# A change to a kernel

A Trainium2 kernel in Tile. Each change is traced through the code before it is run; then its result is given, and at the end why.

## The inputs

From the reference program:

~~~python
D_MODEL = 2048
BATCH = 1
SEQ = 512
DEPTH = 1
MIX_WIDTH = D_MODEL
CONV_WIDTH = MIX_WIDTH // 2
CONV_GROUP = 128
CONV_KSIZE = 3
HEAD_DIM = 128
N_HEADS = (MIX_WIDTH - CONV_WIDTH) // HEAD_DIM
N_KV = 2
GROUP_R = N_HEADS // N_KV
ATTN_WIDTH = N_HEADS * HEAD_DIM
KV_WIDTH = N_KV * HEAD_DIM
CMP_BLOCK = 32
CMP_STRIDE = 16
CMP_HIDDEN = 2 * HEAD_DIM
SEL_BLOCK = 64
SEL_TOP_N = 16
WINDOW = 512
Q_BLOCK = 128
ROPE_THETA = 10000.0
D_FF = -(-8 * D_MODEL // (3 * 256)) * 256
IN_WIDTH = 3 * CONV_WIDTH + ATTN_WIDTH + 6 * KV_WIDTH + 3 * N_HEADS
EPS = 1e-6
NEG_INF = -1e30
FORCE_BONUS = 1e4
kernel_name = 'hymba_conv_nsa_adaln_block'
_drawn_inputs = setup_inputs
def setup_inputs(seed: int = 0) -> dict:
    key = jax.random.key(seed)
    ks = jax.random.split(key, 24)
    f32 = jnp.float32
    L = DEPTH
    def nrm(k, shape, s):
        return jax.random.normal(k, shape, f32) * s
    def gain(k, shape):
        return 1.0 + 0.02 * jax.random.normal(k, shape, f32)
    return {
        'x': nrm(ks[0], (BATCH, SEQ, D_MODEL), 1.0),
        'c': nrm(ks[1], (BATCH, D_MODEL), 1.0),
        'positions': jnp.broadcast_to(jnp.arange(SEQ, dtype=jnp.int32), (BATCH, SEQ)),
        'ada_w': nrm(ks[2], (L, D_MODEL, 6 * D_MODEL), 0.5 * D_MODEL ** -0.5),
        'ada_b': nrm(ks[3], (L, 6 * D_MODEL), 0.01),
        'norm_mix': gain(ks[4], (L, D_MODEL)),
        'norm_ffn': gain(ks[5], (L, D_MODEL)),
        'w_in': nrm(ks[6], (L, D_MODEL, IN_WIDTH), D_MODEL ** -0.5),
        'conv_w': nrm(ks[7], (L, CONV_KSIZE, CONV_WIDTH), CONV_KSIZE ** -0.5),
        'cmp_pe_k': nrm(ks[8], (L, CMP_BLOCK, HEAD_DIM), 0.1),
        'cmp_k_w1': nrm(ks[9], (L, CMP_BLOCK, HEAD_DIM, CMP_HIDDEN), (CMP_BLOCK * HEAD_DIM) ** -0.5),
        'cmp_k_b1': nrm(ks[10], (L, CMP_HIDDEN), 0.01),
        'cmp_k_w2': nrm(ks[11], (L, CMP_HIDDEN, HEAD_DIM), CMP_HIDDEN ** -0.5),
        'cmp_pe_v': nrm(ks[12], (L, CMP_BLOCK, HEAD_DIM), 0.1),
        'cmp_v_w1': nrm(ks[13], (L, CMP_BLOCK, HEAD_DIM, CMP_HIDDEN), (CMP_BLOCK * HEAD_DIM) ** -0.5),
        'cmp_v_b1': nrm(ks[14], (L, CMP_HIDDEN), 0.01),
        'cmp_v_w2': nrm(ks[15], (L, CMP_HIDDEN, HEAD_DIM), CMP_HIDDEN ** -0.5),
        'q_norm': gain(ks[16], (L, HEAD_DIM)),
        'k_norm': gain(ks[17], (L, 3, HEAD_DIM)),
        'out_norm_conv': gain(ks[18], (L, CONV_WIDTH)),
        'out_norm_attn': gain(ks[19], (L, ATTN_WIDTH)),
        'w_out': nrm(ks[20], (L, MIX_WIDTH, D_MODEL), MIX_WIDTH ** -0.5),
        'ffn_w1': nrm(ks[21], (L, D_MODEL, D_FF), D_MODEL ** -0.5),
        'ffn_w3': nrm(ks[22], (L, D_MODEL, D_FF), D_MODEL ** -0.5),
        'ffn_w2': nrm(ks[23], (L, D_FF, D_MODEL), D_FF ** -0.5),
    }
def setup_inputs(seed=0):
    import zlib
    import numpy as np
    out = dict(_drawn_inputs(seed))
    spreads = {}
    factors = {'ada_b': 3.836,
     'norm_mix': 7.184,
     'norm_ffn': 8.0,
     'cmp_pe_k': 8.0,
     'cmp_k_b1': 8.0,
     'cmp_pe_v': 3.921,
     'cmp_v_b1': 64.0,
     'q_norm': 8.0,
     'k_norm': 8.0,
     'out_norm_conv': 24.874,
     'out_norm_attn': 24.633}
    for name, (base, spread) in spreads.items():
        noise = np.random.default_rng([zlib.crc32(name.encode()), seed]).standard_normal(out[name].shape)
        drawn = base * np.exp(spread * noise) if base else spread * noise
        out[name] = __import__('jax').numpy.asarray(drawn.astype(out[name].dtype))
    for name, factor in factors.items():
        out[name] = (out[name] * factor).astype(out[name].dtype)
    return out
~~~

## The kernel

This version passes the check below. Parts that the changes do not touch are left out, as marked.

~~~python
from contextlib import ExitStack
import numpy as np
import concourse.bass as bass
import concourse.tile as tile
from concourse import mybir
from concourse._compat import with_exitstack
F32 = mybir.dt.float32
F32R = mybir.dt.float32r
I32 = mybir.dt.int32
AF = mybir.ActivationFunctionType
ALU = mybir.AluOpType
AX = mybir.AxisListType.X
PSUM = bass.MemoryType.PSUM
P = 128
D = 2048
S = 512
NT = S // P
KC = D // P
HD = 128
NH = 8
NKV = 2
R = NH // NKV
FF = 5632
IN_W = 5656
CMP_BLOCK = 32
CMP_STRIDE = 16
NC_ = (S - CMP_BLOCK) // CMP_STRIDE + 1
NP_ = NKV * NC_
EPS = 1e-6
# ... lines 30 to 36 stand in the diff
ROUND = 1.5 * 2.0 ** 23
PI_IN = 3.1415925
def shape_constants():
    q = np.arange(P)
    ident = np.eye(P, dtype=np.float32)
    causal = np.where(q[None, :] <= q[:, None], 0.0, NEG).astype(np.float32)
    t = np.arange(NT)[None, :, None] * P + q[:, None, None]
    end = np.arange(32)[None, None, :] * CMP_STRIDE + CMP_BLOCK - 1
    seen = (end <= t) & (np.arange(32)[None, None, :] < NC_)
    c01 = seen.astype(np.float32).reshape(P, NT * 32)
    cadd = np.where(seen, 0.0, NEG).astype(np.float32).reshape(P, NT * 32)
    half = np.arange(0, HD, 2, dtype=np.float32) / np.float32(HD)
    inv = (1.0 / (np.float32(10000.0) ** half)).astype(np.float32)
    inv = np.broadcast_to(inv, (P, HD // 2))
    ones = np.ones((P, P), np.float32)
    return np.ascontiguousarray(np.concatenate([ident, ones, causal, cadd, c01, inv], axis=1), np.float32)
CONST_W = 2 * P + 2 * NT * 32 + HD // 2 + P
@with_exitstack
def block_kernel(ctx: ExitStack, tc: tile.TileContext, a: dict, out: bass.AP):
    nc = tc.nc
    w_in, ada_w, w_out = a["w_in"][0], a["ada_w"][0], a["w_out"][0]
    w1, w3, w2 = a["ffn_w1"][0], a["ffn_w3"][0], a["ffn_w2"][0]
    x = a["x"][0]
    def pool(name, bufs=1, stack=ctx, **kw):
        return stack.enter_context(tc.tile_pool(name=name, bufs=bufs, reuse_waits="tile", **kw))
    cp = pool("const")
    def rings(stack, raw, split):
        return (pool("raw", raw, stack=stack), pool("hi", split, stack=stack), pool("lo", split, stack=stack))
    def load_split(ring, src, ko, n, q=nc.sync):
        m = ko * n
        raw = ring[0].tile([P, 1024], F32, tag="raw", name="raw")
        hi = ring[1].tile([P, 1024], F32R, tag="hi", name="whi")
        lo = ring[2].tile([P, 1024], F32R, tag="lo", name="wlo")
        q.dma_start(raw[:, :m].rearrange("p (k n) -> p k n", k=ko), src)
        nc.scalar.copy(hi[:, :m], raw[:, :m])
        nc.vector.tensor_sub(lo[:, :m], raw[:, :m], hi[:, :m].bitcast(F32))
        return tuple(t[:, :m].rearrange("p (k n) -> p k n", k=ko) for t in (hi, lo))
    def mm3(ps, lhs, rhs, first, last):
        nc.tensor.matmul(ps, lhs[0], rhs[1], start=first, stop=False)
        nc.tensor.matmul(ps, lhs[1], rhs[0], start=False, stop=False)
        nc.tensor.matmul(ps, lhs[0], rhs[0], start=False, stop=last)
    def weave(work, side, n):
        due = 0.0
        for _ in work:
            due += n
            while due >= 1:
                next(side, None)
                due -= 1
        for _ in side:
            pass
    def rows(w, k0, ko, c0, n):
        return w[k0 * P:(k0 + ko) * P, c0:c0 + n].rearrange("(k p) n -> p k n", p=P)
    def parts():
        hi = act1.tile([P, S], F32R, tag="ahi", name="ahi")
        lo = act2.tile([P, S], F32R, tag="alo", name="alo")
        return hi, lo
    def rsqrt(dst, ss, width):
        nc.scalar.activation(dst, ss, AF.Sqrt, scale=1.0 / width, bias=eps_t)
        nc.vector.reciprocal(dst, dst)
    ring = rings(ctx, 4, 3)
    accp = pool("acc", 2)
    act1_, act2_ = ExitStack(), ExitStack()
    act1 = pool("act1", KC, stack=act1_)
    act2 = pool("act2", KC, stack=act2_)
    mst = ExitStack()
    mp = pool("masks", 1, stack=mst)
    st0 = ExitStack()
    sp = pool("start", 1, stack=st0)
    cT = cp.tile([P, KC], F32, name="cT")
    nc.sync.dma_start(cT, a["c"].rearrange("b (p k) -> p (b k)", p=P))
    nc.scalar.activation(cT, cT, AF.Silu)
    aring = pool("araw", 8, stack=st0)
    AK = 4
    xts = []
    const = cp.tile([P, 2 * P], F32, name="const")
    masks = mp.tile([P, CONST_W - 2 * P], F32, name="masks")
    nc.scalar.dma_start(const, a["shape_const"][:, 0:2 * P])
    for i in range(NT):
        xt = aring.tile([P, D], F32, tag="araw", name="xt")
        nc.sync.dma_start(xt, x[i * P:(i + 1) * P, :])
        xts.append(xt)
    ident, ones = const[:, 0:P], const[:, P:2 * P]
    causal = masks[:, 0:P]
    cadd = masks[:, P:P + NT * 32].rearrange("p (i n) -> p i n", i=NT)
    c01 = masks[:, P + NT * 32:P + 2 * NT * 32].rearrange("p (i n) -> p i n", i=NT)
    inv = masks[:, P + 2 * NT * 32:P + 2 * NT * 32 + HD // 2]
    eps_t = cp.tile([P, 1], F32, name="eps_t")
    nc.vector.memset(eps_t, EPS)
    ROWS = {"norm_mix": KC, "norm_ffn": KC, "out_norm_conv": 8, "conv_w": 24, "out_norm_attn": 8}
    nrow = sum(ROWS.values())
    NB6 = 6 * KC
    cols = cp.tile([P, nrow], F32, name="cols")
    bcol = cp.tile([P, NB6], F32, name="bcol")
    gsc = cp.tile([P, 2, KC], F32, name="gsc")
    shf = cp.tile([P, 2, KC], F32, name="shf")
    gts = cp.tile([P, NT, 3 * NH], F32, name="gts")
    ada_v = ada_w.rearrange("(p k) n -> p k n", k=KC)
    def ada(ring, width, c0, n, got, bias=False):
        acc = accp.tile([P, 512], F32, tag="acc", name="acc")[:, :n]
        step = min(width // n, KC)
        if bias:
            nc.gpsimd.memset(acc, 0.0)
            nc.sync.dma_start(acc[0:1, :], a["ada_b"][:, c0:c0 + n])
        for k0 in range(0, KC, step):
            raw = ring.tile([P, width], F32, tag="araw", name="araw")
            rv = raw[:, :step * n].rearrange("p (k n) -> p k n", k=step)
            nc.sync.dma_start(rv, ada_v[:, k0:k0 + step, c0:c0 + n])
            for k in range(k0, k0 + step):
                w, s = rv[:, k - k0, :], cT[:, k:k + 1]
                if k == 0 and not bias:
                    nc.vector.tensor_scalar(acc, w, s, None, op0=ALU.mult)
                else:
                    nc.vector.scalar_tensor_tensor(acc, w, s, acc, op0=ALU.mult, op1=ALU.add)
            yield
        got.append(acc)
    def ada_cols(psum_tile, acc, which, m, k0, n):
        ps = psum_tile()
        for c in range(n):
            cs = slice(c * P, (c + 1) * P)
            nc.tensor.transpose(ps[:, cs], acc[:, cs], ident)
        d = (gsc if m else shf)[:, which, k0:k0 + n]
        nc.vector.reduce_sum(d, ps[:, :n * P].rearrange("p (c q) -> p c q", c=n), axis=AX)
        b0 = (which * 3 + m) * KC + k0
        nc.vector.tensor_add(d, d, bcol[:, b0:b0 + n])
        if m:
            g0 = at[("norm_mix", "norm_ffn")[which]] + k0
            nc.vector.scalar_tensor_tensor(d, d, 1.0, cols[:, g0:g0 + n], op0=ALU.add, op1=ALU.mult)
    def quarters(t):
        ps = aux()
        for j in range(4):
            nc.tensor.matmul(ps[32 * j:32 * j + 32, :P], ones[:, 0:32], t[:, j * P:(j + 1) * P], start=True, stop=True,
                             skip_group_check=True)
        return ps[:, :P]
    def row_of(row, t):
        nc.gpsimd.dma_start(row.rearrange("o (j t) -> (o j) t", j=4), t[0:P:32, :P])
    def ada_bcast(row, small, dst, acc):
        nc.scalar.copy(small, quarters(acc))
        row_of(row, small)
        nc.gpsimd.dma_start(dst, row.to_broadcast([P, 512]))
    pp = pool("ps", 4, space=PSUM)
    main = lambda: pp.tile([P, S], F32, tag="main", name="main")
    aux = lambda: pp.tile([P, S], F32, tag="aux", name="aux")
    kvp = ExitStack()
    kp = pool("kvraw", 1, stack=kvp, side="right")
    ksv = kp.tile([P, NT, 512], F32, name="ksv")
# ... lines 182 to 187 stand in the diff
    def x_turned():
        k = 0
        for n in (7,) + (1,) * (KC - 7):
            pss = [(main if c < 4 and n > 1 else aux)() for c in range(n)]
            for i in range(NT):
                for c in range(n):
                    cs = slice((k + c) * P, (k + c + 1) * P)
                    nc.tensor.transpose(pss[c][:, i * P:(i + 1) * P], xts[i][:, cs], ident)
            for c in range(n):
                t = act2.tile([P, S], F32, tag="alo", name="xnT")
                (nc.vector.tensor_copy if (k + c) % 2 else nc.scalar.copy)(t, pss[c])
                xnT.append(t)
            k += n
            yield
    pre = [aring.tile([P, D], F32, tag="araw", name="araw").rearrange("p (k m n) -> p k m n", k=AK, m=2)
           for _ in range(KC // AK)]
    def early_loads():
        for t, raw in enumerate(pre):
            for m in range(2):
                nc.sync.dma_start(raw[:, :, m, :], ada_v[:, t * AK:(t + 1) * AK, m * D:m * D + 2 * P])
    def start_steps(k0, cn):
        an, nq = cn * P, 2 * cn
        acc = accp.tile([P, 512], F32, tag="acc", name="acc")[:, :nq * P]
        if k0 < 2:
            raws = [t[:, :, :, k0 * P:(k0 + 1) * P] for t in pre]
        def load(k):
            raw = aring.tile([P, D], F32, tag="araw", name="araw").rearrange("p (k n) -> p k n", k=AK)
            for m in range(2):
                c0 = m * D + k0 * P
                nc.gpsimd.dma_start(raw[:, :, m * an:(m + 1) * an], ada_v[:, k:k + AK, c0:c0 + an])
            return raw
        own = {0: AK, 1: 2 * AK}.get(k0, KC - (2 * AK if k0 < 10 else AK))
        rest = []
        for k in range(0, KC, AK):
            raw = raws[k // AK] if k0 < 2 else load(k)
            if k < own:
                with tc.issue_after(lows[-1]) if k0 in (1, 2) else ExitStack():
                    for kk in range(AK):
                        w, s = raw[:, kk, :, :] if k0 < 2 else raw[:, kk, :nq * P], cT[:, k + kk:k + kk + 1]
                        to = acc.rearrange("p (m n) -> p m n", m=2) if k0 < 2 else acc
                        if k + kk == 0:
                            nc.vector.tensor_scalar(to, w, s, None, op0=ALU.mult)
                        else:
                            nc.vector.scalar_tensor_tensor(to, w, s, to, op0=ALU.mult, op1=ALU.add)
                yield
            else:
                rest += [(crep[:, k + kk, :], raw[:, kk]) for kk in range(AK)]
        ps = aux()
        rest.append((ones[:, 0:32], acc))
        for r, (lhs, w) in enumerate(rest):
            for j in range(nq):
                nc.tensor.matmul(ps[32 * j:32 * j + 32, :P], lhs,
                                 w[:, j, :] if len(w.shape) == 3 else w[:, j * P:(j + 1) * P], start=r == 0,
                                 stop=r == len(rest) - 1, skip_group_check=True)
        m = 32 * nq
        asb = sp.tile([P, P], F32, tag="asb", name="asb", bufs=2)
        nc.scalar.copy(asb[:m], ps[:m, :P])
        nc.tensor.matmul(ps[:, 256:256 + nq], asb[:m], ident[:m, 0:m:32], start=True, stop=True, skip_group_check=True)
        yield
        for m, d in ((1, gsc), (0, shf)):
            d = d[:, 0, k0:k0 + cn]
            nc.vector.tensor_add(d, ps[:, 256 + m * cn:256 + (m + 1) * cn], bcol[:, m * KC + k0:m * KC + k0 + cn])
            if m:
                g0 = at["norm_mix"] + k0
                nc.vector.scalar_tensor_tensor(d, d, 1.0, cols[:, g0:g0 + cn], op0=ALU.add, op1=ALU.mult)
    vrow = sp.tile([nrow, P], F32, name="vrow")
    brow = sp.tile([NB6, P], F32, name="brow")
    at, r0 = {}, 0
    for name, n in ROWS.items():
        src = a[name].rearrange("l (k p) -> (l k) p", p=P) if name != "conv_w" else \
            a[name][0].rearrange("t (k p) -> (t k) p", p=P)
        nc.scalar.dma_start(vrow[r0:r0 + n, :], src)
        at[name] = r0
        r0 += n
    nc.scalar.dma_start(brow, a["ada_b"].rearrange("l (k p) -> (l k) p", p=P))
    early_loads()
    junk = raw_kv.rearrange("p m g s -> p (m g s)")
    h1, h2 = slice(0, D // 2), slice(D // 2, D)
    q1, q2 = slice(0, 768), slice(768, D)
    warm = sp.tile([P, 1], F32, name="warm")
    nc.scalar.activation(warm, cT[:, 0:1], AF.Square)
    nc.scalar.activation(warm, warm, AF.Sqrt)
    def squares(i):
        sh = sp.tile([P, 2], F32, name=f"sh{i}")
        nc.scalar.activation(junk[:, h1], xts[i][:, h1], AF.Square, accum_out=sh[:, 0:1])
        nc.vector.scalar_tensor_tensor(junk[:, h2], xts[i][:, h2], 1.0, xts[i][:, h2], op0=ALU.mult, op1=ALU.mult,
                                       accum_out=sh[:, 1:2])
        return sh
    def scaled(i, sh):
        ss = sp.tile([P, 1], F32, name=f"ss{i}")
        nc.vector.tensor_add(ss, sh[:, 0:1], sh[:, 1:2])
        rsqrt(ss, ss, D)
        nc.scalar.activation(xts[i][:, q1], xts[i][:, q1], AF.Identity, scale=ss)
        return nc.vector.tensor_scalar(xts[i][:, q2], xts[i][:, q2], ss, None, op0=ALU.mult)
    for i in range(2):
        scaled(i, squares(i))
    sh2, sh3 = squares(2), squares(3)
    scaled(2, sh2)
    normed = scaled(3, sh3).ins
    hT = []
    turned = x_turned()
    next(turned)
    with tc.issue_after(normed):
        for dst, src, n in ((cols, vrow, nrow), (bcol, brow, NB6)):
            ps = aux()
            nc.tensor.transpose(ps[:, :n], src, ident[:n, :n])
            nc.vector.tensor_copy(dst, ps[:, :n])
    ps_kv = [main() for _ in range(4)]
# ... lines 296 to 328 stand in the diff
                for k in ks:
                    mm3(ps, [h[:, tok] for h in hT[k]], [t[:, (k - ks[0]) % 2, :] for t in ws[(k - ks[0]) // 2]],
                        k == ks[0], k == ks[-1])
                if k0 == 0:
                    nc.scalar.copy(dst[:, i, :], ps)
                else:
                    nc.vector.tensor_add(dst[:, i, :], ps, dst[:, i, :])
                yield
    for i, step in enumerate(PLAN):
        weave(start_columns(*step), start_steps(*PLAN[i + 1]) if i + 1 < len(PLAN) else iter(()), 0.7)
    for m in range(2):
# ... lines 340 to 350 stand in the diff
    gad = [dram.tile([1, 512], F32, name=f"gad{n}") for n in range(4)]
    rsd = [dram.tile([1, S], F32, name=f"rsd{c}") for c in range(8)]
    def ffn_part(ring_, width, j):
        got = []
        if j < 8:
            m, j = 1 - j % 2, j // 2
            yield from ada(ring_, width, (3 + m) * D + j * 512, 512, got)
            ada_cols(aux, got[0], 1, m, 4 * j, 4)
        else:
            cs = slice((j - 8) * 512, (j - 7) * 512)
            yield from ada(ring_, width, 5 * D + cs.start, 512, got, bias=True)
            nc.scalar.copy(got[0][:, :P], quarters(got[0]))
            row_of(gfd[:, cs], got[0])
        yield
    def ffn_parts(ring_, width, js):
        for j in js:
            yield from ffn_part(ring_, width, j)
    def beside(work, side, n):
        due = 0.0
        for t, _ in enumerate(work):
            due += n[min(t, len(n) - 1)]
            while due >= 1:
                next(side, None)
                due -= 1
            yield
    qk = ExitStack()
    qp = pool("qkv", 1, stack=qk)
    qT = [qp.tile([P, R, S], F32, name=f"qT{g}") for g in range(NKV)]
    kT = [[qp.tile([P, S], F32, name=f"kT{b}{g}") for g in range(NKV)] for b in range(2)]
    vv = [qp.tile([P, NT, NKV * HD], F32, name=f"vv{b}") for b in range(2)]
    v4 = [qp.tile([P, R * HD], F32, name=f"v4{g}") for g in range(NKV)]
    kcT = qp.tile([P, NKV * 32], F32, name="kcT")
    for g in range(NKV):
        nc.gpsimd.memset(v4[g], 0.0)
    nc.gpsimd.memset(kcT, 0.0)
    rp_ = ExitStack()
    rp = pool("rope", 1, stack=rp_, side="right")
    rt = pool("ropet", 1, stack=rp_, side="right")
    ag_ = ExitStack()
    C, Z = {}, {}
    for name, nt in (("q", NT), ("c", 1), ("s", NT), ("w", NT)):
        C[name] = rp.tile([P, nt, HD], F32, name=f"C{name}")
        Z[name] = rp.tile([P, nt, HD], F32, name=f"Z{name}")
    ag = pool("angle", 1, stack=ag_, side="right")
    posi = ag.tile([P, NT + 1], I32, name="posi")
    nc.vector.memset(posi, 0)
    nc.sync.dma_start(posi[:, 0:NT], a["positions"].rearrange("b (i p) -> p (b i)", p=P),
                      allow_slow_non_contiguous=True)
    ends = a["positions"][:, CMP_BLOCK - 1::CMP_STRIDE].rearrange("b n -> n b")
    for g in range(NKV):
        nc.sync.dma_start(posi[g * NC_:(g + 1) * NC_, NT:NT + 1], ends, allow_slow_non_contiguous=True)
    pos = ag.tile([P, NT + 1], F32, name="pos")
    nc.vector.tensor_copy(pos, posi)
    ang = ag.tile([P, 2, NT + 1, HD // 2], F32, name="ang")
    kk_ = ag.tile([P, 2, NT + 1, HD // 2], F32, name="kk_")
    for i in range(NT + 1):
        nc.vector.tensor_scalar(ang[:, 0, i, :], inv, pos[:, i:i + 1], None, op0=ALU.mult)
    nc.vector.tensor_scalar(kk_[:, 0], ang[:, 0], 1.0 / (2 * np.pi), 0.25, op0=ALU.mult, op1=ALU.add)
    nc.vector.tensor_scalar(kk_[:, 1], ang[:, 0], 1.0 / (2 * np.pi), None, op0=ALU.mult)
    nc.vector.tensor_scalar(kk_, kk_, ROUND, ROUND, op0=ALU.add, op1=ALU.subtract)
    nc.vector.tensor_copy(ang[:, 1], ang[:, 0])
    for part in (PI2_A, PI2_B, PI2_C):
        nc.vector.scalar_tensor_tensor(ang, kk_, -part, ang, op0=ALU.mult, op1=ALU.add)
    nc.vector.tensor_scalar(ang[:, 0], ang[:, 0], np.pi / 2, None, op0=ALU.add)
    nc.vector.tensor_scalar(ang, ang, PI_IN, -PI_IN, op0=ALU.min, op1=ALU.max)
    nc.scalar.activation(ang, ang, AF.Sin)
    gains = ag.tile([P, 4, HD], F32, name="gains")
    nc.sync.dma_start(gains[:, 0, :], a["q_norm"].to_broadcast([P, HD]))
    for m in range(3):
        nc.sync.dma_start(gains[:, 1 + m, :], a["k_norm"][0, m:m + 1, :].to_broadcast([P, HD]))
    for name, m, t0, t1, n in (("q", 0, 0, NT, P), ("c", 1, NT, NT + 1, NP_), ("s", 2, 0, NT, P), ("w", 3, 0, NT, P)):
        f = SCALE if name == "q" else 1.0
        for h in range(2):
            d, e = slice(h * 64, h * 64 + 64), slice(64 - h * 64, 128 - h * 64)
            nt = t1 - t0
            gd = gains[:n, m, None, d].to_broadcast([n, nt, 64])
            ge = gains[:n, m, None, e].to_broadcast([n, nt, 64])
            nc.vector.scalar_tensor_tensor(C[name][:n, :, d], ang[:n, 0, t0:t1, :], f, gd, op0=ALU.mult, op1=ALU.mult)
            nc.vector.scalar_tensor_tensor(Z[name][:n, :, d], ang[:n, 1, t0:t1, :], f * (2 * h - 1), ge,
                                           op0=ALU.mult, op1=ALU.mult)
# ... lines 431 to 453 left out
    def turn_q(g, i, u):
        pt = aux()
        for h in range(R):
            nc.tensor.transpose(pt[:, h * P:(h + 1) * P], u[:, h, :], ident)
        nc.scalar.copy(qT[g][:, :, i * P:(i + 1) * P], pt.rearrange("p (h t) -> p h t", h=R))
    def take_kv(b, i, src):
        turn_kv(b, i, norm_kv(b, i, src))
    def norm_kv(b, i, src):
        nc.scalar.copy(vv[b][:, i, :], src[:, NKV * HD:])
        return normed_rope(src[:, :NKV * HD].rearrange("p (g d) -> p g d", g=NKV), NKV, "sw"[b], i)
    def turn_kv(b, i, u):
        pt = aux()
        for g in range(NKV):
            nc.tensor.transpose(pt[:, g * P:(g + 1) * P], u[:, g, :], ident)
        for g in range(NKV):
            nc.vector.tensor_copy(kT[b][g][:, i * P:(i + 1) * P], pt[:, g * P:(g + 1) * P])
    def token_block(w, c0, lhs, order, pst):
        for j in range(0, KC, 2):
            ws = load_split(ring, rows(w, order[j], 2, c0, 512), 2, 512)
            for i in range(NT):
                for kk in range(2):
                    mm3(pst[i], lhs(order[j] + kk, i), [t[:, kk, :] for t in ws], j + kk == 0, j + kk == KC - 1)
            yield
    def h_tok(k, i):
        return [h[:, i * P:(i + 1) * P] for h in hT[k]]
    HS, HK = S // 2, KC // 2
    every = list(range(KC))
# ... lines 481 to 483 left out
    def compress():
        per = cpool.tile([P, 2, HD], F32, tag="per", name="per")[:CMP_BLOCK]
# ... lines 486 to 489 left out
        for m in range(2):
            pt = aux()
            nc.tensor.transpose(pt[:, :CMP_BLOCK], per[:, m, :], ident[:CMP_BLOCK, :CMP_BLOCK])
            nc.vector.tensor_copy(peT[:, m, :], pt[:, :CMP_BLOCK])
        def blocks(m, l):
            t = cpool.tile([P, 8, NKV, NC_], F32, tag=f"blocks{m}", name=f"blocks{m}", bufs=2)
            h = l // 16 * 16
            for g in range(NKV):
                src = raw_kv[:, m, g, h:h + NC_ * 16].rearrange("p (n r) -> p r n", r=16)[:, l - h:l - h + 8, :]
                nc.vector.tensor_add(t[:, :, g, :], src, peT[:, m, l:l + 8, None].to_broadcast([P, 8, NC_]))
            return t
        ph = aux()
        at_m = (slice(0, NP_), slice(64, 64 + NP_))
        places = [t[:, i:i + 2, :].rearrange("p a (b h) -> p (a b) h", b=2) for t in (ksv, q0) for i in (0, 2)]
        def load_k(l):
            raw = ring[0].tile([P, 1024], F32, tag="raw", name="raw")
            rv = raw.rearrange("p (l h) -> p l h", l=4)
# ... lines 507 to 514 left out
        for l in range(0, CMP_BLOCK, 4):
            if l % 8 == 0:
                bl = [blocks(m, l) for m in range(2)]
            if l == 24:
                late = [cpool.tile([P, 8, NKV, NC_], F32, tag=f"blocks{m}", name="late", bufs=2)
                        .rearrange("p l g n -> p (l g n)") for m in range(2)]
                for m, b1n in enumerate(("cmp_k_b1", "cmp_v_b1")):
                    nc.gpsimd.dma_start(late[0][at_m[m], :256], a[b1n].to_broadcast([NP_, 256]))
                cw2 = [[late[1][:, 0:P], late[1][:, P:2 * P]], [late[1][:, 2 * P:3 * P], late[0][:, 2 * P:3 * P]]]
                for m, w2n in enumerate(("cmp_k_w2", "cmp_v_w2")):
                    for h in range(2):
                        nc.gpsimd.dma_start(cw2[m][h], a[w2n][0, h * P:(h + 1) * P, :])
            yield
# ... lines 528 to 530 left out
            for ll in range(4):
                for m in range(2):
                    nc.tensor.matmul(ph[at_m[m], 0:256], bl[m][:, l % 8 + ll, :, :].rearrange("p g n -> p (g n)"),
                                     rvs[m][:, ll, :], start=l + ll == 0, stop=l + ll == CMP_BLOCK - 1,
                                     skip_group_check=True)
            if l + 16 < CMP_BLOCK:
                vs.append(load_v(l + 16))
# ... lines 538 to 542 left out
        yield
        yield
        yield
        for h in range(2):
            pt = aux()
            nc.tensor.transpose(pt[:, :P], hid[:, h * P:(h + 1) * P], ident)
            for m in range(2):
                nc.vector.tensor_copy(hidT[:, m, h, :], pt[:, at_m[m]])
        pk = aux()
# ... lines 552 to 554 left out
        yield
        pt = aux()
        nc.tensor.transpose(pt[:, :NP_], u[:, 0, :], ident[:NP_, :NP_])
        for g in range(NKV):
            nc.vector.tensor_copy(kcT[:, g * 32:g * 32 + NC_], pt[:, g * NC_:(g + 1) * NC_])
        hrep = cpool.tile([P, 2, HD], F32, tag="per", name="hrep").rearrange("p h (r n) -> p h r n", r=R)
        nc.gpsimd.memset(hrep, 0.0)
        for g in range(NKV):
# ... lines 563 to 565 left out
            pv = aux()
# ... lines 567 to 571 left out
        yield
    def before_attention():
        behind = None
        for i in range(2 * NT):
# ... lines 576 to 582 left out
            yield
        behind()
        yield from compress()
    first_tile = []
    def conv_tile(c, k):
        raw = ring[0].tile([P, 1024], F32, tag="raw", name="raw")
        hi = ring[1].tile([P, 1024], F32R, tag="hi", name="whi")
        lo = ring[2].tile([P, 1024], F32R, tag="lo", name="wlo")
        m = 2 * 3 * P
        src = w_in[k * P:(k + 2) * P, 0:3 * 1024].rearrange("(k p) (b n) -> p k b n", p=P, b=3)
        rv = raw[:, :m].rearrange("p (k b n) -> p k b n", k=2, b=3)
        for kk in range(2):
            nc.sync.dma_start(rv[:, kk], src[:, kk, :, c * P:(c + 1) * P])
        nc.scalar.copy(hi[:, :m], raw[:, :m])
        return hi, lo, nc.vector.tensor_sub(lo[:, :m], raw[:, :m], hi[:, :m].bitcast(F32)).ins
    def token_blocks():
        for c0, take in ((CKW, lambda i, ps: take_kv(1, i, ps)), (CQ + 512, lambda i, ps: take_q(1, i, ps))):
            pst = [main() for _ in range(NT)]
            yield from token_block(w_in, c0, h_tok, every, pst)
            if c0 == CQ + 512:
                first_tile.append(conv_tile(0, 0))
# ... lines 604 to 606 left out
            for i, ps in enumerate(pst):
# ... lines 608 to 620 left out
    for g in range(NKV):
        for b in range(2):
            nc.scalar.copy(khi[g][:, b, :], kT[b][g])
# ... lines 624 to 628 left out
    def attention_steps():
        units = [(g, i) for g in range(NKV) for i in range(NT)]
        plan = [[] for _ in range(R * len(units) + R + 5)]
        for u, (g, i) in enumerate(units):
            o = {}
            t = R * u + 2
            plan[t - 2].append(lambda g=g, i=i, o=o: cmp_products(g, i, o))
            plan[t - 1].append(lambda g=g, i=i, o=o: cmp_scores(g, i, o))
            plan[t].append(lambda g=g, i=i, o=o: cmp_turn(g, i, o))
            plan[t + 1].append(lambda g=g, i=i, o=o: cmp_out(g, i, o))
            for h in range(R):
                s = {}
                if h % 2 == 0:
                    plan[t + h - 1].append(lambda g=g, i=i, h=h, o=o: query_parts(g, i, o, h))
                plan[t + h].append(lambda g=g, i=i, h=h, s=s, o=o: scores(g, i, h, s, o))
                plan[t + h + 1].append(lambda g=g, i=i, h=h, s=s: turn(g, i, h, s))
                plan[t + h + 2].append(lambda g=g, i=i, h=h, s=s, o=o: values(g, i, h, s, o))
            plan[t + R + 2].append(lambda g=g, i=i, o=o: head_norm(g, i, o))
            plan[t + R + 3].append(lambda g=g, i=i, o=o: head_turn(g, i, o))
        for stages in plan:
            for stage in reversed(stages):
                stage()
            yield
    def gates(g, i, h0, n):
        return gts[:, i, :].rearrange("p (h b) -> p h b", b=3)[:, g * R + h0:g * R + h0 + n]
    def queries(g, i, h):
        return qT[g][:, h, i * P:(i + 1) * P]
    def cmp_products(g, i, o):
        pc = aux()
        for h in range(R):
            nc.tensor.matmul(pc[h * 32:(h + 1) * 32, :P], kcT[:, g * 32:(g + 1) * 32], queries(g, i, h),
                             start=True, stop=True, skip_group_check=True)
        o["scT"] = ap_.tile([P, P], F32, tag="scT", name="scT")
        nc.scalar.copy(o["scT"], pc[:, :P])
    def cmp_scores(g, i, o):
        pc = aux()
        nc.tensor.transpose(pc[:, :P], o["scT"], ident)
# ... lines 666 to 669 left out
        nc.vector.reduce_max(mx, sc, axis=AX)
        nc.vector.tensor_sub(sc, sc, mx[:, :, None].to_broadcast([P, R, 32]))
        nc.scalar.activation(sc, sc, AF.Exp)
        nc.vector.reduce_sum(mx, sc, axis=AX)
# ... lines 674 to 677 left out
    def cmp_turn(g, i, o):
        pt = aux()
        nc.tensor.transpose(pt[:, :P], o["sc"].rearrange("p h n -> p (h n)"), ident)
        nc.scalar.copy(o["scT"], pt[:, :P])
    def cmp_out(g, i, o):
        po = aux()
        nc.tensor.matmul(po, o["scT"], v4[g], start=True, stop=True)
        o["o4"] = ap_.tile([P, R, HD], F32, tag="o4", name="o4")
        nc.scalar.copy(o["o4"], po.rearrange("p (h d) -> p h d", h=R))
# ... lines 687 to 695 left out
    def query_parts(g, i, o, h):
        hi, lo = o["q", h // 2] = [ap_.tile([P, 2, P], F32R, tag=t, name=t) for t in ("qhi", "qlo")]
        src = qT[g][:, h:h + 2, i * P:(i + 1) * P]
        nc.scalar.copy(hi, src)
        nc.vector.tensor_sub(lo, src, hi.bitcast(F32))
    def scores(g, i, h, s, o):
# ... lines 702 to 704 left out
        wide, one = both(aux, i)
        b0 = 0
        for w in wide:
            n = w.shape[1]
            mm3(w, [q[:, h % 2, :] for q in o["q", h // 2]], [t[g][:, b0:b0 + n, :L] for t in kp2], True, True)
            b0 += n
        b0 = 0
        for w in wide:
# ... lines 713 to 715 left out
            nc.vector.tensor_reduce(nm[:, b0:b0 + n], w, axis=AX, op=ALU.max, negate=True)
# ... lines 717 to 722 left out
    def turn(g, i, h, s):
        wide, one = both(aux, i)
        for b in range(2):
            for kb in range(i + 1):
                ks = slice(kb * P, (kb + 1) * P)
                nc.tensor.transpose(one[b][:, ks], s["p"][b][:, ks], ident)
        tw, s["pT"] = both(ptile, i)
        for w, t in zip(wide, tw):
            nc.scalar.copy(t, w)
    def values(g, i, h, s, o):
        po = aux()
# ... lines 734 to 748 left out
    def head_turn(g, i, o):
        pt = aux()
        for h in range(R):
            nc.tensor.transpose(pt[:, h * P:(h + 1) * P], o["o4"][:, h, :], ident)
        gain = cols[:, at["out_norm_attn"] + g * R:at["out_norm_attn"] + (g + 1) * R, None].to_broadcast([P, R, P])
        nc.vector.tensor_mul(qT[g][:, :, i * P:(i + 1) * P], pt.rearrange("p (h t) -> p h t", h=R), gain)
    yT = [None] * KC
    def y_parts(ks):
        for k in ks:
            src = qT[(k - 8) // R][:, k % R, :] if k >= 8 else yc[k]
            yT[k] = parts()
            for h, t in enumerate(yT[k]):
                part = src[:, h * HS:(h + 1) * HS]
                nc.scalar.copy(t[:, 0:HS], part)
                nc.vector.tensor_sub(t[:, HS:S], part, t[:, 0:HS].bitcast(F32))
    def conv(c):
        pst = {b: main() for b in (1, 2, 0)}
        m = 2 * 3 * P
        for k in range(0, KC, 2):
# ... lines 768 to 775 left out
            for b in (1, 2, 0):
                for kk in range(2):
                    s = slice((kk * 3 + b) * P, (kk * 3 + b + 1) * P)
                    mm3(pst[b], [hi[:, s], lo[:, s]], hT[k + kk], k + kk == 0, k + kk == KC - 1)
                yield
# ... lines 781 to 783 left out
        nc.scalar.copy(cc, pst[1])
# ... lines 785 to 792 left out
        normed_later.append((c, y, sq))
    normed_later, scaled_later = [], []
    def norm_y():
        for c, y, sq in normed_later:
# ... lines 797 to 802 left out
            scaled_later.append((y, gain, rs))
# ... lines 804 to 808 left out
    def convs():
        for c in range(8):
            yield from conv(c)
# ... lines 812 to 814 left out
        def tile(self, shape, dtype, tag, name):
            free = [kT[0][0], kT[1][0], kT[0][1], kT[1][1], *((yc[7], yc[6]) if self.n < 112 else (v4[0],))]
            self.n += 1
            return free[self.n % len(free)]
    def gates_beside():
        places = Places()
        yield from ffn_parts(places, 512, range(3, 11))
        yield from ada(places, 512, 2 * D, 512, acc_g, bias=True)
# ... lines 823 to 839 left out
    x2T = hp.tile([P, KC, S], F32, name="x2T")
# ... lines 841 to 852 left out
    def x2_turned(n):
        for k in range(4 * n, 4 * n + 4):
            ps = aux()
            for i in range(NT):
                nc.tensor.transpose(ps[:, i * P:(i + 1) * P], x2s[n][:, i, (k % 4) * P:(k % 4 + 1) * P], ident)
            nc.scalar.activation(x2T[:, k, :], ps, AF.Identity, scale=gsc[:, 1, k:k + 1])
    def x2_half_turned(h):
        for k0 in (12, 14):
            ps = aux()
# ... lines 862 to 873 left out
    def after_taken(side):
        while True:
# ... lines 876 to 878 left out
            yield
    def beside_block(n, ga):
# ... lines 881 to 884 left out
        for t, _ in enumerate(after_taken(side)):
# ... lines 886 to 893 left out
            yield
# ... lines 895 to 906 left out
    def norm_half(h):
        if not norm:
            norm["rb"] = aux()
        rb = norm["rb"]
        cs = slice(h * HS, (h + 1) * HS)
        for i in (2 * h, 2 * h + 1):
            dg = norm[i] = tp.tile([P, P], F32, tag="dg", name="dg")
            r2 = tp.tile([P, 1], F32, tag="r2", name="r2")
            nc.vector.reduce_sum(r2, ss2[:, i, :], axis=AX)
            rsqrt(r2, r2, D)
            nc.vector.tensor_scalar(dg, ident, r2, None, op0=ALU.mult)
            nc.tensor.matmul(rb[:, i * P:(i + 1) * P], ones, dg, start=True, stop=True)
        nc.scalar.copy(rbs[:, cs], rb[:, cs])
# ... lines 920 to 922 left out
    def modulated(h, k0, n):
# ... lines 924 to 928 left out
        for k in range(k0, k0 + n):
            if h:
                one = hC[p][:, k % HK, :]
            else:
                one = act1.tile([P, S], F32R, tag="ahi", name=f"hC{p}")
                hC.setdefault(p, []).append(one)
            src, sh = x2T[:, k, cs], shf[:, 1, k:k + 1]
            nc.scalar.activation(one[:, 0:HS], src, AF.Identity, bias=sh)
            last = nc.vector.scalar_tensor_tensor(one[:, HS:S], src, sh, one[:, 0:HS].bitcast(F32), op0=ALU.add,
# ... lines 938 to 945 left out
    def h_parts(p, src, k0, n):
        hi, lo = hC[p][:, k0:k0 + n, 0:HS], hC[p][:, k0:k0 + n, HS:S]
        nc.scalar.copy(hi, src)
        nc.vector.tensor_sub(lo, src, hi.bitcast(F32))
    def last_block_steps(order, pst, first_half):
        c0, kept = 3 * 512, {}
        for j in range(0, KC, 2):
            rg = (ring[0], keep, keep) if j == HK else ring
            ws = load_split(rg, rows(w_out, order[j], 2, c0, 512), 2, 512)
            if j >= HK:
                kept[j] = ws
            for i in range(NT if j < HK else 2):
                for kk in range(2):
                    mm3(pst[i], y_tok(order[j] + kk, i), [t[:, kk, :] for t in ws], j + kk == 0, j + kk == KC - 1)
            yield
        residual(3, ga, pst, range(2))
        js = list(range(HK + 2, KC, 2)) + [HK]
        for j in js:
            if j == js[2]:
                first_half()
            for i in range(2, NT):
                for kk in range(2):
                    mm3(pst[i], y_tok(order[j] + kk, i), [t[:, kk, :] for t in kept[j]], False, j == HK and kk == 1)
            yield
# ... lines 970 to 1001 left out
    def blocks(u):
        b = {}
        pl = zone[1] if u in zoned else ring[0]
        for name in (11, "t", 22, 12, 21):
            pl_, tag = (t2p, "t2") if name == "t" else (pl, "raw")
# ... lines 1007 to 1011 left out
    def block(u, q):
        return rows(w1 if q % 10 == 1 else w3, 0 if q < 20 else HK, HK, u * P, P)
    hi_ins = [None]
    def w_hi(t):
        hi = ring[1].tile([P, HK * P], F32R, tag="hi", name="whi")
        hi_ins[-1] = nc.scalar.copy(hi, t).ins
        return hi
    lo_ins = [None]
    def w_lo(t, hi):
        lo = ring[2].tile([P, HK * P], F32R, tag="lo", name="wlo")
        lo_ins[-1] = nc.vector.tensor_sub(lo, t, hi.bitcast(F32)).ins
        return lo
    def product(ps, wt, p, first, last):
        ks = [slice(k * P, (k + 1) * P) for k in range(HK)]
        for k in range(HK):
            nc.tensor.matmul(ps, wt[0][:, ks[k]], hc(p, k), start=first and k == 0, stop=False, skip_group_check=True)
        for k in range(HK):
            nc.tensor.matmul(ps[:, HS:], wt[1][:, ks[k]], hc(p, k)[:, 0:HS], start=False, stop=last and k == HK - 1,
                             skip_group_check=True)
# ... lines 1031 to 1033 left out
    def take(to, ps):
        nc.scalar.copy(to, ps[:, 0:HS])
# ... lines 1036 to 1065 left out
    def plain_steps():
# ... lines 1067 to 1069 left out
        def make(u, q, w, j):
            o = os[u]
            def load():
                t = o["b"][q] = ring[0].tile([P, HK * P], F32, tag="raw", name="raw")
# ... lines 1074 to 1076 left out
            def one(s, i):
                if j == 0:
                    o[w, i] = (main, aux)[w]()
                product(o[w, i], (s["hi"], s["lo"]), 1 + 2 * i + j, j == 0, j == 1)
            def mm(s):
                one(s, 0)
                if j == 0 and len(three) < 3:
                    three.append((one, s))
# ... lines 1085 to 1103 left out
    def strassen_steps(u):
# ... lines 1105 to 1135 left out
        def make(p, q, total, bank, first, last):
            def mm(s):
                if first:
                    o[bank] = (main if bank == "x" else aux)()
                product(o[bank], (s["hi"], s["lo"]), p, first, last)
# ... lines 1141 to 1163 left out
    for u in range(PLAIN, NU):
# ... lines 1165 to 1168 left out
        if late:
            order.append(late)
# ... lines 1171 to 1201 left out
    for n, s in enumerate(order):
# ... lines 1203 to 1245 left out
    def a_parts_(b, p):
# ... lines 1247 to 1266 left out
        A_["first"] = nc.scalar.copy(hi[:, :n], src).ins
        A_["last"] = nc.vector.tensor_sub(lo[:, :n], src, hi[:, :n].bitcast(F32)).ins
        A_[b, p] = hi, lo
    def w_load(b, p, j):
# ... lines 1271 to 1273 left out
        def place():
            W["n"] = W.get("n", -1) + 1
            m = W["n"] % 10
            pl, tag = (ring[0], "raw") if m < 4 else (t2p, "t2") if m < 6 else (wz, "w")
# ... lines 1278 to 1301 left out
    def w_split(b, p, j):
# ... lines 1303 to 1305 left out
        lo = ring[2].tile([P, HN], F32R, tag="lo", name="wlo")
        W["last"] = nc.vector.tensor_sub(lo, t, hi.bitcast(F32)).ins
        W[b, p, j] = hi, lo
    def banks(b, p):
        pools = (main, aux) if b % 2 == 0 else (aux, main)
        return {5: "y", 3: "y", 2: "z"}.get(p, "x"), pools[p in (5, 3, 2)]
    def multiply(b, p, js, done=None):
# ... lines 1313 to 1317 left out
        if (b, p, js) == (0, 1, [0]):
            hi, lo = W[b, p, 0]
            for m, (x_, w) in enumerate(((ahi, lo), (ahi, hi), (alo, hi))):
                for t in range(2):
                    for c in range(2):
                        nc.tensor.matmul(ps[2 * t + c], x_[:, 0, t * P:(t + 1) * P], w[:, c * 512:(c + 1) * 512],
                                         start=m == 0, stop=False, skip_group_check=True)
            return
        for t in range(2):
            tok = slice(t * P, (t + 1) * P)
            for c in range(2):
                cs = slice(c * 512, (c + 1) * 512)
                for j in js:
                    hi, lo = W[b, p, j]
                    for m, (x_, w) in enumerate(((ahi, lo), (alo, hi), (ahi, hi))):
                        nc.tensor.matmul(ps[2 * t + c], x_[:, j, tok], w[:, cs],
                                         start=m == 0 and j == 0 and p in (1, 5, 2),
                                         stop=m == 2 and j == GS[b] - 1 and p in (3, 2, 4), skip_group_check=True)
                if done:
                    done(t, c)
    def evict(b, p):
# ... lines 1339 to 1342 left out
        for t in range(2):
            for h in range(2):
# ... lines 1345 to 1347 left out
                if b == 0 and p in (2, 5, 6, 4):
                    nc.scalar.copy(y, ps)
                else:
                    nc.vector.tensor_add(y, ps, y)
            if last and p in (3, 7, 2):
                due.append((2 * r + t, c))
# ... lines 1354 to 1401 left out
    with tc.issue_after(A_["last"]), tc.issue_after(A_["first"]), tc.issue_after(W["last"]), tc.issue_after(W["hi"]):
# ... lines 1403 to 1405 left out
    for n, (b, p, j) in enumerate(units):
# ... lines 1407 to 1421 left out
                gf = krp.tile([P, GM, S], F32, tag="k0", name="k0").rearrange("p j s -> p (j s)")[:, :D]
# ... lines 1423 to 1442 left out
INS = ["x", "c", "positions", "ada_w", "ada_b", "norm_mix", "norm_ffn", "w_in", "conv_w", "cmp_pe_k", "cmp_k_w1",
# ... lines 1444 to 1460 left out
~~~

## The check

Each version is built for the chip and then run in the instruction-level simulator with its race detector on. The run must end, and the outputs must be finite and agree with the reference within bounds. A version can fail by a data race, a semaphore race, a deadlock, NaN or inf, wrong values, a read of memory that it has not written, or a refusal by the build. The simulator fills memory that was never written with NaN and refuses most reads of bytes that still belong to an earlier tile. Tile gives a tile its slot at its first write; tiles of one tag take their slots in the order in which the code first writes them, while other ready work may be reordered; a deadlock over slots is found when the kernel is built.

## Change 1, to the kernel above

~~~diff
--- before.py
+++ after.py
@@ -30,7 +30,7 @@
 NEG = -1e30
 SCALE = HD ** -0.5
 CQ, CKC, CVC, CKS, CKW = 3072, 4096, 4352, 4608, 5120
-CGL = IN_W - P
+CGL = IN_W - 32
 PI2_A = 6.28125
 PI2_B = float(np.float32(np.floor((2 * np.pi - PI2_A) * 2.0 ** 20) / 2.0 ** 20))
 PI2_C = float(np.float32(2 * np.pi - PI2_A - PI2_B))
@@ -182,6 +182,7 @@
     q0 = kp.tile([P, NT, 512], F32, name="q0")
     raw_kv = kp.tile([P, 2, NKV, S], F32, name="raw_kv")
     PLAN = [(0, 1), (1, 1)] + [(k, 2) for k in range(2, KC, 2)]
+    gsum = sp.tile([P, 32], F32, name="gsum")
     crep = sp.tile([P, KC, 32], F32, name="crep")
     nc.vector.tensor_copy(crep, cT[:, :, None].to_broadcast([P, KC, 32]))
     xnT = []
@@ -296,33 +297,37 @@
     ps_gl = aux()
     lows = []
     steps = start_steps(*PLAN[0])
-    first = [load_split(ring, rows(w_in, 0, 1, c0, n), 1, n) for c0, n in ((CKC, 512), (CGL, P), (CKS, 512), (CQ, 512))]
+    first = [load_split(ring, rows(w_in, 0, 1, c0, n), 1, n) for c0, n in ((CKC, 512), (CKS, 512), (CQ, 512))]
+    nc.vector.reduce_sum(gsum, ident.rearrange("p (j c) -> p c j", j=4), axis=AX)
     nc.sync.dma_start(masks, a["shape_const"][:, 2 * P:])
     weave(steps, turned, 3.0)
     def start_columns(k0, n):
         for k in range(k0, k0 + n):
-            h = raw_kv[:, 0, k % 2, :]
+            h = raw_kv[:, k // 2 % 2, k % 2, :]
             nc.scalar.activation(h, xnT[k], AF.Identity, scale=gsc[:, 0, k:k + 1], bias=shf[:, 0, k:k + 1])
             hi, lo = parts()
             nc.scalar.copy(hi, h)
             lows.append(nc.vector.tensor_sub(lo, h, hi.bitcast(F32)).ins)
             hT.append((hi, lo))
+        if (k0 + n) % 4 == 0:
+            g0 = k0 + n - 4
+            w = ring[0].tile([P, 1024], F32, tag="raw", name="raw")[:, :P].rearrange("p (k n) -> p k n", k=4)
+            nc.sync.dma_start(w, rows(w_in, g0, 4, CGL, 32))
+            for j in range(4):
+                nc.tensor.matmul(ps_gl[32 * j:32 * j + 32, :], w[:, j, :], raw_kv[:, j // 2, j % 2, :], start=g0 == 0,
+                                 stop=g0 + 4 == KC, skip_group_check=True)
         w = load_split(ring, rows(w_in, k0, n, CKC, 512), n, 512) if k0 else first[0]
         for c in range(4):
             for kk in range(n):
                 mm3(ps_kv[c], [t[:, kk, c * P:(c + 1) * P] for t in w], hT[k0 + kk], k0 + kk == 0, k0 + kk == KC - 1)
             yield
-        w = load_split(ring, rows(w_in, k0, n, CGL, P), n, P) if k0 else first[1]
-        for kk in range(n):
-            mm3(ps_gl, [t[:, kk, :] for t in w], hT[k0 + kk], k0 + kk == 0, k0 + kk == KC - 1)
-        yield
         for c0, dst, ends in ((CKS, ksv, (0, 1, 2, 4, 8, 12, 16)), (CQ, q0, (0, 1, 2, 6, 10, 14, 16))):
             if k0 + n not in ends:
                 continue
             ks = range(ends[ends.index(k0 + n) - 1], k0 + n)
             m = min(len(ks), 2)
             ws = [load_split(ring, rows(w_in, k, m, c0, 512), m, 512) for k in ks[::2]] if k0 else \
-                [first[2 if c0 == CKS else 3]]
+                [first[1 if c0 == CKS else 2]]
             for i in range(NT):
                 ps = aux()
                 tok = slice(i * P, (i + 1) * P)
@@ -340,11 +345,12 @@
         for g in range(NKV):
             (nc.vector.tensor_copy if g else nc.scalar.copy)(raw_kv[:, m, g, :], ps_kv[m * NKV + g])
     gl = accp.tile([P, S], F32, tag="acc", name="acc")
-    nc.scalar.activation(gl[96:P, :], ps_gl[96:P, :], AF.Sigmoid)
+    nc.scalar.copy(gl, ps_gl)
+    pt = aux()
     for i in range(NT):
-        pt = aux()
-        nc.tensor.transpose(pt[:, 0:32], gl[96:P, i * P:(i + 1) * P], ident[96:P, 96:P])
-        nc.vector.tensor_copy(gts[:, i, :], pt[:, 8:32])
+        nc.tensor.matmul(pt[:, 32 * i:32 * i + 32], gl[:, i * P:(i + 1) * P], gsum, start=True, stop=True,
+                         skip_group_check=True)
+    nc.scalar.activation(gts, pt[:, :NT * 32].rearrange("p (i n) -> p i n", i=NT)[:, :, 8:32], AF.Sigmoid)
     st0.close()
     dram = ctx.enter_context(tc.tile_pool(name="spill", bufs=1, space=bass.MemoryType.DRAM))
     gfd = dram.tile([1, D], F32, name="gfd")
~~~

### Trace

1. The diff, hunk by hunk.
 - `CGL` goes from 5528 to 5624.
 - `gsum` [128, 32] F32 is added to the `start` pool.
 - `first` drops its gate entry, so three split loads remain. `gsum` is filled by a VectorE `reduce_sum` over `ident`.
 - `h` moves from two slices of `raw_kv` to four.
 - When `(k0 + n) % 4 == 0`, a gate tile is loaded into tag `raw` and four F32 matmuls write the quadrants of `ps_gl`.
 - The old gate load, its `mm3` and one `yield` go. `first[2 if ... else 3]` becomes `first[1 if ... else 2]`.
 - At the end `ps_gl` is copied to `gl` (tag `acc`), four matmuls against `gsum` fill one `aux` tile, and one Sigmoid writes `gts`.

2. Does `CGL` still reach the right columns? IN_W = 3072 + 1024 + 1536 + 24 = 5656, so `rows(w_in, g0, 4, 5624, 32)` ends exactly at 5656. The 24 gate columns are 8..31 of that block. The old code took the last 32 of 128 rows and then `8:32`, which are the same columns. The source view is [128, 4, 32] and the destination is `[:, :P]` viewed as [128, 4, 32]. The last dimension is contiguous in 128-byte runs and the row index tops out at 16*128 = 2048, so the access stays in bounds.

3. What does `gsum` hold? `ident.rearrange("p (j c) -> p c j", j=4)` reduced over j gives 1 where p % 32 == c, otherwise 0. The input is [128, 32, 4] and the output [128, 32], both F32 in SBUF, which is legal on VectorE. `const` is loaded earlier by `nc.scalar.dma_start(const, ...)`. `gsum` is therefore written in full before its only readers, the last matmuls, and those are emitted before `st0.close()`.

4. Does the slice of `raw_kv` that a gate matmul reads hold the right `h`? The writer uses `raw_kv[:, k // 2 % 2, k % 2, :]`, which is slot k % 4.
 PLAN gives k0 + n = 1, 2, 4, 6, 8, ..., 16, so the branch fires at 4, 8, 12 and 16 with g0 = 0, 4, 8 and 12.
 First firing: slots 0 and 1 come from the steps k0 = 0 and 1, slots 2 and 3 from k0 = 2, and j reads slot j = k.
 Middle, g0 = 4: k = 4, 5 go to slots 0, 1 in step (4,2), and k = 6, 7 to slots 2, 3 in step (6,2).
 Last, g0 = 12: the same with 12..15. No slot is overwritten in program order before its matmul is emitted.

5. Is the overwrite at k = 4 ordered after the PE reads of g0 = 0? Both touch the same tile through tracked access patterns, so the ScalarE write gets a write-after-read wait on the matmul. The earlier `junk` writes by ScalarE and VectorE, which cover all 2048 columns, get ordinary write-after-write waits. The closing copies of `ps_kv` into `raw_kv` likewise follow the g0 = 12 reads.

6. Do the four quadrant groups disturb one another in `ps_gl`? Output j covers partitions 32j..32j+31 and 512 F32 columns, exactly one bank. `start=g0 == 0` sets the first flag once per quadrant. The Trainium skill's PSUM page says that flag clears bits over the bank times the quadrants written, and that groups in different quadrants are independent. At g0 = 4, 8 and 12 every quadrant therefore accumulates. The contraction uses all 128 rows, so no two row tiles share the bank. Stationary [128, 32] and moving [128, 512] are both F32.

7. Could slots lock up?
 The gate tile is the next `raw` write after earlier `raw` tiles whose split readers (ScalarE copy, VectorE subtract) are already emitted. Its own readers are the four matmuls that follow at once, and those need only `h` values already emitted.
 Tags `hi` and `lo` have 3 slots, and `first` now makes 3 split tiles rather than 4, which all fit before any product.
 `ps_gl` now gets its first write in step (2,2) instead of (0,1). At that point `weave` has drained the previous `start_steps`, and that side's `aux` tile has its final reads emitted. Each `aux` in the CKS/CQ loop is evacuated before the next. After that `ps_gl` holds one of 4 slots, the side one and the loop one: three at most.

8. Does the removed `yield` break `weave`? Step (0,1) now yields 4 + 4 + 4 = 12 times, and at 0.7 that makes 8 calls of `next(side, None)` before the final drain `for _ in side`. The side still finishes. `lows[-1]`, used by `issue_after` in sides k0 = 1 and 2, is appended before the work's first yield, so it exists.

9. Are the indices into `first` consistent? The order is CKC, CKS, CQ: `first[0]` for `ps_kv`, `first[1]` for CKS, `first[2]` for CQ. At k0 = 0, n = 1, both `ends` contain 1, and `(k - ks[0]) // 2` is 0. The name `w` is rebound by `load_split` after the gate branch, so the `ps_kv` products get the split pair.

10. Is the closing arithmetic right? `gl` is written on all 128 partitions from a `ps_gl` whose four quadrants are all written. The matmul with lhsT `gl[:, i*128:(i+1)*128]` and rhs `gsum` gives out[t, c] = sum over j of gl[32j + c, t], the full sum over k with tokens on partitions. The four outputs use columns 32i..32i+31 of one bank. Each sets the first flag, which clears bits but not data, and nothing accumulates later, so earlier columns survive. Sigmoid then reads `[:, :, 8:32]` as [128, 4, 24] and writes `gts` of the same shape. Sigmoid after the sum and the transpose matches sigmoid before a transpose.

11. Space during the start phase, per partition: araw 65536, raw 16384, hi and lo 24576, acc 4096, act1 and act2 65536, masks 1792, const 1024, kvraw 24576, which is 203520. The other `const` pool tiles are about 1408 and the start tiles, with `gsum` and small tiles rounded to 32 bytes, about 4512. The total is 209440 against 208 KiB = 212992, so 3552 bytes are left. Rounding the ten tiny tiles up to 128 bytes costs about 1 KiB more and still fits.

12. Precision: the gate path drops the three-term split for direct F32 products, which loses no bits relative to the split.

13. Weighing: no fault survives. The riskiest new access is the gate matmul reading four `raw_kv` slices that ScalarE soon rewrites; the matching k % 4 slots and the tracked write-after-read dependency close it. The `aux` slot taken later by `ps_gl` comes second and closes on the count of three. The forecast is a pass.

Verdict before the run: it passes the check (chance of passing: 88 in 100).

### Result

The version passed the check. It also gave the right result on a Trainium2 chip.

## Why change 1 passed

A near version was refused by the build:

~~~text
ValueError: Not enough space for pool "kvraw" with 24 kb per partition, max_allocated=0 in MemoryType.SB. There was 21.3125 kb per partition left
  Pool allocated at kernel.py:61
  line 1472, in kernel: block_kernel(tc, args, out)
~~~

From that version to this one:

~~~diff
--- before.py
+++ after.py
@@ -183,5 +183,4 @@
     raw_kv = kp.tile([P, 2, NKV, S], F32, name="raw_kv")
     PLAN = [(0, 1), (1, 1)] + [(k, 2) for k in range(2, KC, 2)]
-    glw = sp.tile([P, KC, 32], F32, name="glw")
     gsum = sp.tile([P, 32], F32, name="gsum")
     crep = sp.tile([P, KC, 32], F32, name="crep")
@@ -300,12 +299,10 @@
     steps = start_steps(*PLAN[0])
     first = [load_split(ring, rows(w_in, 0, 1, c0, n), 1, n) for c0, n in ((CKC, 512), (CKS, 512), (CQ, 512))]
-    nc.scalar.dma_start(glw, w_in[:, CGL:].rearrange("(k p) n -> p k n", p=P))
     nc.vector.reduce_sum(gsum, ident.rearrange("p (j c) -> p c j", j=4), axis=AX)
-    glh = []
     nc.sync.dma_start(masks, a["shape_const"][:, 2 * P:])
     weave(steps, turned, 3.0)
     def start_columns(k0, n):
         for k in range(k0, k0 + n):
-            h = raw_kv[:, 0, k % 2, :]
+            h = raw_kv[:, k // 2 % 2, k % 2, :]
             nc.scalar.activation(h, xnT[k], AF.Identity, scale=gsc[:, 0, k:k + 1], bias=shf[:, 0, k:k + 1])
             hi, lo = parts()
@@ -313,20 +310,15 @@
             lows.append(nc.vector.tensor_sub(lo, h, hi.bitcast(F32)).ins)
             hT.append((hi, lo))
+        if (k0 + n) % 4 == 0:
+            g0 = k0 + n - 4
+            w = ring[0].tile([P, 1024], F32, tag="raw", name="raw")[:, :P].rearrange("p (k n) -> p k n", k=4)
+            nc.sync.dma_start(w, rows(w_in, g0, 4, CGL, 32))
+            for j in range(4):
+                nc.tensor.matmul(ps_gl[32 * j:32 * j + 32, :], w[:, j, :], raw_kv[:, j // 2, j % 2, :], start=g0 == 0,
+                                 stop=g0 + 4 == KC, skip_group_check=True)
         w = load_split(ring, rows(w_in, k0, n, CKC, 512), n, 512) if k0 else first[0]
         for c in range(4):
             for kk in range(n):
                 mm3(ps_kv[c], [t[:, kk, c * P:(c + 1) * P] for t in w], hT[k0 + kk], k0 + kk == 0, k0 + kk == KC - 1)
-            yield
-        if (k0 + n) % 4 == 0:
-            if not glh:
-                for name in ("glhi", "gllo"):
-                    glh.append(sp.tile([P, KC, 32], F32R, name=name))
-                nc.scalar.copy(glh[0], glw)
-                nc.vector.tensor_sub(glh[1], glw, glh[0].bitcast(F32))
-            for m, (w, h) in enumerate(((0, 1), (1, 0), (0, 0))):
-                for j in range(4):
-                    k = k0 + n - 4 + j
-                    nc.tensor.matmul(ps_gl[32 * j:32 * j + 32, :], glh[w][:, k, :], hT[k][h], start=k < 4 and m == 0,
-                                     stop=k >= KC - 4 and m == 2, skip_group_check=True)
             yield
         for c0, dst, ends in ((CKS, ksv, (0, 1, 2, 4, 8, 12, 16)), (CQ, q0, (0, 1, 2, 6, 10, 14, 16))):
~~~

The change could most easily have broken on SBUF space in the start phase. The near version held the gate weights in three `sp` tiles: `glw`, `glhi` and `gllo`, each [128, 16, 32] of 4-byte elements, 2048 bytes per partition and 6144 together. Its build had 21.3125 kb left for `kvraw`, which needs 24, so it was 2752 bytes short. The message names the pool that failed, not the tiles that took the room; removing those three is the difference in start-phase storage that the diff prints.

The passing version adds only `gsum` (128 bytes) and stages each 32-column gate block in an existing `raw` slot through `ring[0].tile([P, 1024], F32, tag="raw", name="raw")`. Adding 6144 bytes to what was left gives 27.3125 kb, 3392 bytes above the need.

Without stored splits, the products read `h` directly, so four must survive until each gate product. `raw_kv[:, k // 2 % 2, k % 2, :]` gives slot k % 4 inside a tile `kvraw` already has, and Tile orders later rewrites after the reads. The deciding rule, that all pools open together must fit, comes from the message; the sizes come from the code.

The trace in hindsight. The forecast was right. Step 11 decided it by adding up the start-phase pools; steps 4 and 5 closed the reuse of `raw_kv`, and step 7 the slots.

One false figure: step 11, "so 3552 bytes are left". The message and the 6144 removed bytes give 27.3125 - 24 = 3.3125 kb, or 3392 bytes. The listed tile sizes do add up to 209440; the 160-byte gap is not explained by printed lines.

Step 12's claim that direct F32 products lose no bits against the split is a guess; the pass settles only that the accuracy sufficed. The simulator and chip passes settle the doubts about quadrant accumulation and slots for this kernel.

To carry over. When a change keeps a weight resident beside nearly full pools, add up in bytes every pool open at that moment, all precision copies of the weight included; staging through an existing ring slot avoids that growth.
